# A change to a kernel

A Trainium2 kernel in raw Bass. Each change is traced through the code before it is run; then its result is given, and at the end why.

## The inputs

From the reference program:

~~~python
D_MODEL = 1024
BATCH = 1
SEQ = 256
DEPTH = 1
DEC_BATCH = 8
DEC_SEQ = 16
PAST_LEN = 128
CHUNK = 64
D_RNN = D_MODEL
N_LRU_BLOCKS = 16
LRU_BLOCK = D_RNN // N_LRU_BLOCKS
CONV_WIDTH = 4
LRU_C = 8.0
MLP_CHUNK = 128
N_MLP_GROUPS = 4
MLP_GROUP_DIM = D_MODEL // 8
D_MLP = N_MLP_GROUPS * MLP_GROUP_DIM
SPLITS = (D_RNN, 2 * D_RNN, 2 * D_RNN + D_MLP, 2 * D_RNN + 2 * D_MLP, 2 * D_RNN + 2 * D_MLP + D_MODEL)
N_IN = 2 * D_RNN + 2 * D_MLP + 2 * D_MODEL
N_EXPERTS = 32
TOP_K = 4
D_EXPERT = D_MODEL
SWIGLU_LIMIT = 7.0
SWIGLU_ALPHA = 1.702
MOE_BLOCK = 128
RMS_EPS = 1e-6
LN_EPS = 1e-5
kernel_name = "hawk_gmlp_moe_streaming_step"
_drawn_inputs = setup_inputs
def setup_inputs(seed: int = 0) -> dict:
    key = jax.random.key(seed)
    ks = iter(jax.random.split(key, 40))
    def nrm(shape, scale):
        return jax.random.normal(next(ks), shape, jnp.float32) * scale
    u_a = jax.random.uniform(next(ks), (DEPTH, D_RNN), jnp.float32, minval=0.9, maxval=0.999)
    return {
        "x_prompt": nrm((BATCH, SEQ, D_MODEL), 1.0),
        "x_sample": nrm((DEC_BATCH, DEC_SEQ, D_MODEL), 1.0),
        "state_conv": nrm((DEPTH, DEC_BATCH, CONV_WIDTH - 1, D_RNN), 1.0),
        "state_h": nrm((DEPTH, DEC_BATCH, D_RNN), 0.5),
        "norm1_g": 1.0 + nrm((DEPTH, D_MODEL), 0.02),
        "w_in": nrm((DEPTH, D_MODEL, N_IN), D_MODEL ** -0.5),
        "conv_w": nrm((DEPTH, CONV_WIDTH, D_RNN), CONV_WIDTH ** -0.5),
        "conv_b": nrm((DEPTH, D_RNN), 0.01),
        "w_rg": nrm((DEPTH, N_LRU_BLOCKS, LRU_BLOCK, LRU_BLOCK), LRU_BLOCK ** -0.5),
        "b_rg": nrm((DEPTH, D_RNN), 0.01),
        "w_ig": nrm((DEPTH, N_LRU_BLOCKS, LRU_BLOCK, LRU_BLOCK), LRU_BLOCK ** -0.5),
        "b_ig": nrm((DEPTH, D_RNN), 0.01),
        "lru_lambda": jnp.log(u_a) - jnp.log1p(-u_a),
        "ln_v_g": 1.0 + nrm((DEPTH, D_MLP), 0.02),
        "ln_v_b": nrm((DEPTH, D_MLP), 0.01),
        "w_s": nrm((DEPTH, N_MLP_GROUPS, MLP_CHUNK, MLP_CHUNK), MLP_CHUNK ** -0.5),
        "b_s": 1.0 + nrm((DEPTH, N_MLP_GROUPS, MLP_CHUNK), 0.1),
        "w_proj_a": nrm((DEPTH, D_RNN, D_MODEL), D_RNN ** -0.5),
        "w_proj_b": nrm((DEPTH, D_MLP, D_MODEL), D_MLP ** -0.5),
        "w_out": nrm((DEPTH, D_MODEL, D_MODEL), D_MODEL ** -0.5),
        "norm2_g": 1.0 + nrm((DEPTH, D_MODEL), 0.02),
        "w_router": nrm((DEPTH, D_MODEL, N_EXPERTS), D_MODEL ** -0.5),
        "b_router": nrm((DEPTH, N_EXPERTS), 0.01),
        "w_gate_up": nrm((DEPTH, N_EXPERTS, D_MODEL, 2 * D_EXPERT), D_MODEL ** -0.5),
        "b_gate_up": nrm((DEPTH, N_EXPERTS, 2 * D_EXPERT), 0.01),
        "w_down": nrm((DEPTH, N_EXPERTS, D_EXPERT, D_MODEL), D_EXPERT ** -0.5),
        "b_down": nrm((DEPTH, N_EXPERTS, D_MODEL), 0.01),
        "final_norm_g": 1.0 + nrm((D_MODEL,), 0.02),
    }
def setup_inputs(seed=0):
    import zlib
    import numpy as np
    out = dict(_drawn_inputs(seed))
    spreads = {}
    factors = {'b_rg': 23.801,
     'b_ig': 15.854,
     'ln_v_g': 2.831,
     'ln_v_b': 4.607,
     'b_gate_up': 8.0,
     'b_down': 8.0,
     'final_norm_g': 9.685}
    for name, (base, spread) in spreads.items():
        noise = np.random.default_rng([zlib.crc32(name.encode()), seed]).standard_normal(out[name].shape)
        drawn = base * np.exp(spread * noise) if base else spread * noise
        out[name] = __import__('jax').numpy.asarray(drawn.astype(out[name].dtype))
    for name, factor in factors.items():
        out[name] = (out[name] * factor).astype(out[name].dtype)
    return out
~~~

## The kernel

This version passes the check below. Parts that the changes do not touch are left out, as marked.

~~~python
from contextlib import ExitStack
import concourse.bass as bass
from concourse import mybir
ALU = mybir.AluOpType
ACT = mybir.ActivationFunctionType
F32 = mybir.dt.float32
F32R = mybir.dt.float32r
BF16 = mybir.dt.bfloat16
I32 = mybir.dt.int32
U32 = mybir.dt.uint32
AX_X = mybir.AxisListType.X
P = 128
D = 1024
CB = D // P
# ... lines 15 to 17 left out
TT = T // P
# ... lines 19 to 23 left out
NE = 32
# ... lines 25 to 28 left out
UC = 512
MIX_RING = 2
MIX_SPLIT = 3
SLOTS = 64
RING_AT = (65536, 73728, 81920, 90112, 155648, 163840, 49152, 57344, 0, 24576, 8192, 32768, 16384, 40960, 139264, 147456)
RINGS = len(RING_AT)
# ... lines 35 to 50 left out
OVER_STEP = 2 * SLOTS
OVER_SLOTS = tuple((LOADS[LAST] + m_) % RINGS for m_ in range(EXP_U))
OVER_ROWS = 5
OVER_GROUP = 8
OVER_GROUPS = -(-(T * TOPK // (SLOTS + 1)) // OVER_GROUP)
OVER_N = OVER_GROUP * OVER_GROUPS + 1
COMBINE_BANKS = (4, 6, 4)
def strips(shape):
    w = NE if shape is WIDE else SLOTS
    owner = [x for width, x in shape for _ in range(width // w)]
    return [(w * i, w, x) for i, x in enumerate(owner)]
FAR = 1000.0
G1_R, CBIAS_R, BRG_R, BIG_R, LAM_R, CONVW_R = 0, 8, 16, 24, 32, 40
N2_R = CONVW_R + CW * CB
ROWS = N2_R + CB
LOGIT_BANKS = (4, 5, 7)
POS_BANKS, COUNT_BANK = (4, 5, 1), 0
def hawk_gmlp_moe_streaming_step(
    nc, x_prompt, x_sample, state_conv, state_h, norm1_g, w_in, conv_w, conv_b, w_rg, b_rg, w_ig, b_ig,
    lru_lambda, ln_v_g, ln_v_b, w_s, b_s, w_proj_a, w_proj_b, w_out, norm2_g, w_router, b_router,
    w_gate_up, b_gate_up, w_down, b_down, final_norm_g,
    y_prompt, y_sample, new_conv_prompt, new_h_prompt, new_conv_sample, new_h_sample, new_v_sample,
):
    base = (nc.sbuf_base + 31) // 32 * 32
    with ExitStack() as ctx:
        def at(name, offset, shape, dt=F32):
            return nc.alloc_sbuf_tensor_at(name, shape, dt, offset=base + offset)
        def sem(name):
            return ctx.enter_context(nc.semaphore(name))
        split_h = at("split_h", 0, [P, MIX_SPLIT, KB, UC], F32R)
        split_l = at("split_l", 24576, [P, MIX_SPLIT, KB, UC], F32R)
        raw = at("raw", 49152, [P, MIX_RING, KB, UC])
        wexp = [at(f"wexp{i}", offset, [P, 2 * D]) for i, offset in enumerate(RING_AT)]
# ... lines 84 to 95 left out
        xt = at("xt", 102400, [P, CB, P])
        g1 = at("g1", 106496, [P, 2, UC])
        u1 = at("u1", 110592, [P, 2, UC])
# ... lines 99 to 107 left out
        bias_hl = at("bias_hl", 114688, [2 * NE, 2 * D], F32R)
# ... lines 109 to 113 left out
        pos_q = at("pos_q", 180224, [P, TT, NE])
# ... lines 115 to 118 left out
        sel = at("sel", 174592, [2 * NE, P], F32R)
        gtab = at("gtab", 175104, [P, TT, NE, 2])
        gcol = at("gcol", 175872, [P, TT, 2, 2])
        tg = at("tg", 175936, [P, 2])
        gate_now = at("gate_now", 175968, [P, 1])
        pick = at("pick", 186880, [P, TT, P])
# ... lines 125 to 138 left out
        ident = at("ident", 210432, [P, P])
        iota_s = at("iota_s", 209920, [P, P])
        cols = at("cols", 210944, [P, N2_R])
        tri = at("tri", 211232, [P, P], BF16)
# ... lines 143 to 145 left out
        over_f = at("over_f", 100544, [1, OVER_N])
        gat = at("gat", 100736, [P, TT, NE])
        h0 = small[:, 0:64].rearrange("p (c b) -> p c b", b=ST)
        st8 = small[:, 64:128]
# ... lines 150 to 155 stand in the diff
        brb = at("brb", 101984, [P, NE])
        lg = at("lg", 106496, [P, TT, NE])
        lgr = at("lgr", 106880, [P, TT, NE])
        mx = at("mx", 107264, [P, TT, 8])
        ex = at("ex", 107392, [P, TT, NE])
        logits_q = at("logits_q", 107776, [P, T])
        mask = at("mask", 112128, [P, TT, NE], BF16)
        iota_p = at("iota_p", 98432, [P, P])
        gat_t = at("gat_t", 201728, [3 * NE, T], F32R)
        gat3 = at("gat3", 203264, [P, TT, 3, NE])
# ... lines 166 to 175 left out
        xn2 = at("xn2", 126976, [P, TT, D])
        squares = at("squares", 201728, [P, D])
        squares3 = at("squares3", 126976, [P, 2, UC])
# ... lines 179 to 182 left out
        n2c = small[:, 256:264]
        ps = ctx.enter_context(nc.psum_tensor("ps", [P, 8, 512], F32))
        x_loaded, rows_loaded = [sem(f"x_loaded{t}") for t in range(TT)], sem("rows_loaded")
        lruw_loaded, ws_loaded, ln_loaded = sem("lruw_loaded"), sem("ws_loaded"), sem("ln_loaded")
        late_loaded, y_loaded, bias_loaded = sem("late_loaded"), sem("y_loaded"), sem("bias_loaded")
        fnb_loaded = sem("fnb_loaded")
        mix_landed = [sem(f"mix_landed{i}") for i in range(MIX_RING)]
        exp_landed = [sem(f"exp_landed{i}") for i in range(RINGS)]
        high_done, low_done, unit_used = sem("high_done"), sem("low_done"), sem("unit_used")
        const_ready, pool_step, dve_step = sem("const_ready"), sem("pool_step"), sem("dve_step")
        zeroed = sem("zeroed")
        squared, rstd_in, rstd_out, xs_ready = sem("squared"), sem("rstd_in"), sem("rstd_out"), sem("xs_ready")
        rows_turned, rows_copied, xs_turned, xn_high, xn_ready = (
            sem("rows_turned"), sem("rows_copied"), sem("xs_turned"), sem("xn_high"), sem("xn_ready"))
        lam_in, lam_exp, lam_ln_in, lam_ln, lam_ready = (
            sem("lam_in"), sem("lam_exp"), sem("lam_ln_in"), sem("lam_ln"), sem("lam_ready"))
        z_ready, z_evac, conv_done = sem("z_ready"), sem("z_evac"), sem("conv_done")
        gates_mm, gates_read, decay_ready, mult_in, mult_ready, lru_ready, scanned = (
            sem("gates_mm"), sem("gates_read"), sem("decay_ready"), sem("mult_in"), sem("mult_ready"),
            sem("lru_ready"), sem("scanned"))
        vmix_read = sem("vmix_read")
        v_mm, v_read, ln_in, ln_out, v_ready = sem("v_mm"), sem("v_read"), sem("ln_in"), sem("ln_out"), sem("v_ready")
        ws_turned, ws_ready, vmix_mm, yb_ready = sem("ws_turned"), sem("ws_ready"), sem("vmix_mm"), sem("yb_ready")
        pb_mm, pb_read, pa_mm, mrg_ready, wo_mm, y_ready = (
            sem("pb_mm"), sem("pb_read"), sem("pa_mm"), sem("mrg_ready"), sem("wo_mm"), sem("y_ready"))
        st_packed, st_turned, st_ready = sem("st_packed"), sem("st_turned"), sem("st_ready")
        sq2, r2_in, r2_out, xn2_ready, y_turned, yt_ready, wr_loaded, wr_ready = (
            sem("sq2"), sem("r2_in"), sem("r2_out"), sem("xn2_ready"), sem("y_turned"), sem("yt_ready"),
            sem("wr_loaded"), sem("wr_ready"))
        logits_mm, top_ready, top_exp, mask_ready, pos_mm, post_mm, gat3_ready, gtab_ready = (
            sem("logits_mm"), sem("top_ready"), sem("top_exp"), sem("mask_ready"), sem("pos_mm"),
            sem("post_mm"), sem("gat3_ready"), sem("gtab_ready"))
        quarters_mm, quarters_ready = sem("quarters_mm"), sem("quarters_ready")
        gat_ready = sem("gat_ready")
        pick_ready, pick_used, sel_ready, sel_used = (
            sem("pick_ready"), sem("pick_used"), sem("sel_ready"), sem("sel_used"))
        order_ready, table_ready, column_ready, column_seen = (
            sem("order_ready"), sem("table_ready"), sem("column_ready"), sem("column_seen"))
        gathered, xt_ready, tg_ready, pick_tg_ready, out_ready, combined, y_added, gcol_ready = (
            sem("gathered"), sem("xt_ready"), sem("tg_ready"), sem("pick_tg_ready"), sem("out_ready"), sem("combined"),
            sem("y_added"), sem("gcol_ready"))
        wexp_used, gu_mm, clipped, up_clipped, silu_done, act_ready, act_turned, act_t_high, act_t_low = (
            sem("wexp_used"), sem("gu_mm"), sem("clipped"), sem("up_clipped"), sem("silu_done"), sem("act_ready"),
# ... lines 226 to 231 stand in the diff
            sem("sq3"), sem("r3_in"), sem("r3_out"), [sem(f"out_final{t}") for t in range(TT)], sem("stored"))
        def halves(w):
            return w.rearrange("o (h j p) n -> (o h) p j n", j=KB, p=P)
        win, wpa, wpb, wout = halves(w_in), halves(w_proj_a), halves(w_proj_b), halves(w_out)
        wgu = w_gate_up.rearrange("o e (k p) n -> (o e) k p n", p=P)
        wdn = w_down.rearrange("o e (m p k) n -> (o e) m p (k n)", k=2, p=P)
        def mix_unit(n):
            if n < PB_U:
                c = IN_CHUNKS[n // 2]
                return win[n % 2][:, :, c * UC:(c + 1) * UC]
            if n < PA_U:
                c = n - PB_U
                return wpb[0][:, :, c * UC:(c + 1) * UC]
            w, m = (wpa, n - PA_U) if n < WO_U else (wout, n - WO_U)
            return w[m % 2][:, :, m // 2 * UC:(m // 2 + 1) * UC]
# ... lines 247 to 250 left out
        def exp_slot(unit):
            return wexp[unit % RINGS][:]
        def wait_part(eng, ready, parts, k, i, unit):
            if i < parts - 1:
                eng.wait_ge(ready, (parts - 1) * k + i + 1)
            else:
                eng.wait_ge(unit_used, unit + 1)
# ... lines 258 to 260 left out
        def _(sp):
# ... lines 262 to 271 left out
            for n in range(MIX_U):
# ... lines 273 to 275 left out
                if n == PA_U:
                    sp.wait_ge(v_ready, 1)
                    sp.dma_start(new_v_sample.rearrange("o b s d -> (o b s) d"), v[:, 2, :]).then_inc(stored, 16)
# ... lines 279 to 282 left out
            sp.wait_ge(stored, 16)
# ... lines 284 to 297 left out
            sp.dma_start(new_conv_prompt.rearrange("o b k d -> (o b k) d"), state_out[0:3, :]).then_inc(stored, 16)
            sp.dma_start(new_conv_sample.rearrange("o b k d -> (o b k) d"), state_out[3:27, :]).then_inc(stored, 16)
            sp.dma_start(new_h_prompt.rearrange("o b d -> (o b) d"), state_out[27:28, :]).then_inc(stored, 16)
            sp.dma_start(new_h_sample.rearrange("o b d -> (o b) d"), state_out[28:36, :]).then_inc(stored, 16)
# ... lines 302 to 307 left out
            for n in range(RINGS, 2 * EXP_U):
                sp.wait_ge(wexp_used, n - RINGS + 1)
                sp.dma_start(exp_slot(n), exp_unit(n % 2, n // 2)).then_inc(exp_landed[n % RINGS], 16)
            sp.wait_ge(order_ready, 1)
            def load_pass(unit, later, ids, ring):
                for n in range(EXP_U * len(ids)):
                    m, x = n // len(ids), n % len(ids)
                    sp.wait_ge(wexp_used, later + (unit + n - ring(n) + 1))
                    sp.dma_start(exp_slot(unit + n), exp_unit(ids[x], m)).then_inc(exp_landed[(unit + n) % RINGS], 16)
# ... lines 317 to 329 left out
            for t, dst in ((0, y_prompt[:, 0:P, :].rearrange("o p d -> (o p) d")), (1, y_prompt[:, P:2 * P, :].rearrange("o p d -> (o p) d")),
                           (2, y_sample.rearrange("b s d -> (b s) d"))):
                sp.wait_ge(out_final[t], 1)
                sp.dma_start(dst, y[:, t, :]).then_inc(stored, 16)
            sp.wait_ge(stored, 8 * 16)
        @block.gpsimd
        def _(pool):
            step = [0]
            def link(ins):
                step[0] += 1
                ins.then_inc(pool_step, 1)
                pool.wait_ge(pool_step, step[0])
            link(pool.memset(ident[:], 0.0))
            pool.affine_select(out=ident[:], in_=ident[:], compare_op=ALU.not_equal, fill=1.0, base=0,
                               pattern=[[-1, P]], channel_multiplier=1).then_inc(const_ready, 1)
            pool.memset(lruw[:], 0.0).then_inc(zeroed, 1)
            pool.memset(ws_raw[:, 1], 0.0).then_inc(zeroed, 1)
            pool.memset(xpad[:, :, 0:CW - 1], 0.0).then_inc(const_ready, 1)
# ... lines 348 to 356 left out
            pool.dma_start(lng[:], ln_v_g.broadcast_to([P, DM])).then_inc(ln_loaded, 16)
            pool.dma_start(lnb[:], ln_v_b.broadcast_to([P, DM])).then_inc(ln_loaded, 16)
            pool.dma_start(bsb[:], b_s.broadcast_to([P, MG, P])).then_inc(ln_loaded, 16)
            link(pool.memset(tri[:], 1.0))
            link(pool.affine_select(out=tri[:], in_=tri[:], compare_op=ALU.is_gt, fill=0.0, base=0,
                                    pattern=[[1, P]], channel_multiplier=-1))
            link(pool.memset(ones_b[:], 1.0))
            for k in range(2):
                pool.wait_ge(ws_ready, k + 1)
                pool.affine_select(out=wst[:, k], in_=wst[:, k], compare_op=ALU.is_ge, fill=0.0, base=0,
                                   pattern=[[0, MG], [1, P]], channel_multiplier=-1).then_inc(const_ready, 1)
# ... lines 368 to 377 left out
            pool.affine_select(out=onehot[:], in_=onehot[:], compare_op=ALU.not_equal, fill=1.0, base=-3 * NE,
                               pattern=[[-1, NE]], channel_multiplier=1).then_inc(const_ready, 1)
            pool.dma_start(brb[:], b_router.broadcast_to([P, NE])).then_inc(late_loaded, 16)
            pool.wait_ge(gates_mm, 4)
            pool.dma_start(fnb[:], final_norm_g.rearrange("(o d) -> o d", o=1).broadcast_to([P, D])).then_inc(fnb_loaded, 16)
            pool.wait_ge(unit_used, PA_U)
            for k in range(2):
                pool.dma_start(bias_raw[k * NE:(k + 1) * NE, :], b_gate_up.rearrange("o e n -> (o e) n")).then_inc(bias_loaded, 16)
            pool.wait_ge(mrg_ready, CB)
            pool.dma_start(wr[:], w_router.rearrange("o (c p) e -> p (o c) e", p=P)).then_inc(wr_loaded, 16)
# ... lines 388 to 393 stand in the diff
                      allow_small_or_imprecise_dtypes=True).then_inc(const_ready, 1)
            def picks(it, shape):
                pool.wait_ge(column_ready, it)
                pool.sem_inc(column_seen, 1)
                for t in range(TT):
                    s0 = 0
                    for width, x in shape:
                        i_ = pool.tensor_scalar(pick[:, t, s0:s0 + width], iota_p[:, 0:width], pos_e[:, t, x:x + 1], None, ALU.is_equal)
                        s0 += width
                i_.then_inc(pick_ready, 1)
# ... lines 404 to 406 left out
            def two_columns(it, a, b):
                pool.wait_ge(pick_used, it)
                pool.tensor_copy(pos_e[:, :, 0:1], pos_q[:, :, bass.ds(a, 1)])
                pool.tensor_copy(pos_e[:, :, 1:2], pos_q[:, :, bass.ds(b, 1)]).then_inc(column_ready, 1)
            def gates_and_bias(it, a, b, split):
                pool.tensor_copy(gcol[:, :, 0:1, :], gtab[:, :, bass.ds(a, 1), :])
                pool.tensor_copy(gcol[:, :, 1:2, :], gtab[:, :, bass.ds(b, 1), :]).then_inc(gcol_ready, 1)
                pool.wait_ge(sel_used, it)
                pool.tensor_copy(sel[:, 0:split], onehot[0:2 * NE, bass.ds(a, 1)].broadcast_to([2 * NE, split]))
                pool.tensor_copy(sel[:, split:P], onehot[0:2 * NE, bass.ds(b, 1)].broadcast_to([2 * NE, P - split])).then_inc(sel_ready, 1)
            def prepare(it, unit):
                ranks, shape = UNITS[unit]
# ... lines 419 to 421 left out
                else:
                    one_column(it, pos_q, ids[0])
                picks(it, shape)
                gates_and_bias(it, ids[0], ids[-1], min(shape[0][0], 96))
            pool.tensor_copy(sel[:].rearrange("p (x s) -> p x s", x=2), onehot[0:2 * NE, 0:2].unsqueeze(2).broadcast_to([2 * NE, 2, SLOTS])).then_inc(sel_ready, 1)
            pool.wait_ge(gtab_ready, 1)
            pool.tensor_copy(gcol[:], gtab[:, :, 0:2, :]).then_inc(gcol_ready, 1)
# ... lines 429 to 433 left out
            with pool.Fori(0, OVER_GROUPS) as a:
                with pool.If(a < groups_on):
                    for b in range(OVER_GROUP):
# ... lines 437 to 441 left out
                        gates_and_bias(it, e, e, SLOTS)
# ... lines 443 to 445 left out
        def _(act):
            def high(n):
# ... lines 448 to 450 left out
                act.activation(split_h[:, n % MIX_SPLIT], raw[:, n % MIX_RING], ACT.Copy).then_inc(high_done, 1)
# ... lines 452 to 459 left out
            for c in range(CB):
                act.wait_ge(xs_turned, c + 1)
                act.activation(act_h[:, c, :], ps[:, c, 0:T], ACT.Identity, scale=cols[:, G1_R + c:G1_R + c + 1]).then_inc(xn_high, 1)
# ... lines 463 to 480 left out
            def sigmoids(hf):
                for k, (dst, r) in enumerate(((lru_r, BRG_R), (lru_i, BIG_R))):
                    act.wait_ge(gates_mm, 2 * hf + k + 1)
                    for b in range(4):
                        bank = 4 * (1 - k) + b
# ... lines 486 to 488 left out
                        i_ = act.activation(dst[:, b], ps[:, bank, 0:T], ACT.Sigmoid, bias=cols[:, col:col + 1])
                    i_.then_inc(gates_read, 1)
            def decays(hf):
                act.wait_ge(lam_ready, 1)
                act.wait_ge(gates_read, 2 * hf + 1)
                for b in range(4):
                    act.activation(lru_a[:, b], lru_r[:, b], ACT.Exp, scale=st8[:, 48 + 4 * hf + b:49 + 4 * hf + b])
                for b in range(4):
                    i_ = act.activation(lru_r[:, b], lru_r[:, b], ACT.Tanh, scale=st8[:, 56 + 4 * hf + b:57 + 4 * hf + b])
# ... lines 498 to 519 left out
            act.preload_act_table(ACT.Sqrt)
            def square(k, t):
# ... lines 522 to 525 left out
                act.activation(squares[:, UC * (n % 2):UC * (n % 2) + UC], y[:, t, UC * k:UC * k + UC], ACT.Square,
                               accum_out=rt[:, 48 + n:49 + n]).then_inc(sq2, 1)
            def evacuate_turned(k, t):
                act.wait_ge(y_turned, TT * k + t + 1)
                act.activation(yt[:, 4 * k:4 * k + 4, t * P:(t + 1) * P],
                               ps[:, 4 + t, :].rearrange("p (c t) -> p c t", t=P), ACT.Copy).then_inc(yt_ready, 1)
            def normalise(t):
                act.activation(xn2[:, t, :], y[:, t, :], ACT.Copy, scale=rt[:, 8 + t:9 + t]).then_inc(xn2_ready, 1)
# ... lines 534 to 542 left out
            evacuate_turned(1, 1)
            act.wait_ge(quarters_mm, 1)
            act.activation(logits_q[:], ps[:, 3, 0:T], ACT.Copy).then_inc(quarters_ready, 1)
            act.wait_ge(unit_used, MIX_U)
# ... lines 547 to 555 stand in the diff
            act.wait_ge(top_ready, TT)
# ... lines 557 to 563 stand in the diff
                    for c in range(4):
                        i_ = act.activation(xt[:, 4 * k + c, :], ps[:, 4 + k, c * P:(c + 1) * P], ACT.Copy, scale=n2c[:, 4 * k + c:4 * k + c + 1])
                    i_.then_inc(xt_ready, 1)
            def experts_pass(it, used, loads, last):
                for j in range(2):
                    act.wait_ge(clipped, it * 2 + (j + 1))
                    act.activation(g1[:, j], g1[:, j], ACT.Silu, scale=ALPHA).then_inc(silu_done, 1)
                if last:
                    act.preload_act_table(ACT.Sqrt)
                else:
                    evacuate_tokens(it + 1, (0,))
                act.wait_ge(act_turned, it * 2 + 1)
                act.activation(act_t[:, 0:4, :].rearrange("p c s -> p (c s)"), ps[:, 0, :], ACT.Copy).then_inc(act_t_high, 1)
                if not last:
                    evacuate_tokens(it + 1, (1,))
                act.wait_ge(gate_ready, it + 1)
                if last:
                    for c in range(2):
                        act.wait_ge(last_mm, c + 1)
                        act.activation(out_h[:, UC * c:UC * c + UC], ps[:, 6 + c, :], ACT.Copy, scale=gate_now[:, 0:1]).then_inc(last_high, 1)
                    return
# ... lines 585 to 591 stand in the diff
            groups_on = act.value_load(cnt_i[0:1, 0:1], min_val=0, max_val=OVER_GROUPS)
            with act.Fori(0, OVER_GROUPS) as a:
                with act.If(a < groups_on):
                    for b in range(OVER_GROUP):
# ... lines 596 to 598 left out
            for n in range(2 * TT):
# ... lines 600 to 603 left out
                act.activation(squares3[:, n % 2], y[:, t, UC * c:UC * c + UC], ACT.Square, accum_out=rt[:, 32 + n:33 + n]).then_inc(sq3, 1)
# ... lines 605 to 608 left out
        def _(dve):
            step = [0]
            def link(ins):
                step[0] += 1
                ins.then_inc(dve_step, 1)
                dve.wait_ge(dve_step, step[0])
# ... lines 615 to 619 left out
            link(dve.tensor_scalar(st8[:, 4:4 + TT], st8[:, 0:TT], 1.0 / D, RMS_EPS, ALU.mult, ALU.add))
# ... lines 621 to 626 left out
            dve.tensor_copy(n2c, ps[:, 0, N2_R:ROWS])
# ... lines 628 to 649 left out
            dve.tensor_scalar(one, st8[:, 24:32], 1.0, None, ALU.add).then_inc(lam_ln_in, 1)
# ... lines 651 to 672 left out
            def lru(hf):
                cs = slice(4 * hf, 4 * hf + 4)
# ... lines 675 to 692 left out
                dve.tensor_copy(pack[:, cs, 28:36], xc[:, cs, SEQ:T].rearrange("p c (b s) -> p c b s", s=SF)[:, :, :, SF - 1]).then_inc(st_packed, 1)
                link(dve.tensor_tensor(ga[:, cs], xc[:, cs], ga[:, cs], ALU.mult))
            def lru_split(hf):
                cs = slice(4 * hf, 4 * hf + 4)
                dve.wait_ge(unit_used, PB_U)
                link(dve.tensor_copy(act_h[:, cs], ga[:, cs]))
                dve.tensor_tensor(act_l[:, cs], ga[:, cs], act_h[:, cs].bitcast(F32), ALU.subtract).then_inc(lru_ready, 1)
# ... lines 700 to 717 left out
            dve.tensor_tensor(v[:], v[:], lnb[:].unsqueeze(1).broadcast_to([P, TT, DM]), ALU.add).then_inc(v_ready, 1)
# ... lines 719 to 729 left out
            for c in range(NZ):
# ... lines 731 to 738 left out
                if c == 2:
                    dve.wait_ge(z_evac, 4 + 8)
                    dve.wait_ge(const_ready, 2)
# ... lines 742 to 760 left out
            for k in range(2):
                for b in range(4):
# ... lines 763 to 767 left out
                    link(dve.tensor_tensor(gate_a[:, c, :], gate_a[:, c, :], gate_b[:, c, :], ALU.add))
# ... lines 769 to 773 left out
            link(dve.tensor_copy(bias_hl[:], bias_raw[:]))
            dve.tensor_tensor(bias_hl[NE:2 * NE, :], bias_raw[NE:2 * NE, :], bias_hl[NE:2 * NE, :].bitcast(F32), ALU.subtract)
            def add_mix(k, t):
                wait_part(dve, wo_mm, TT, k, t, WO_U + 2 * k + 1)
                dve.tensor_tensor(y[:, t, UC * k:UC * k + UC], y[:, t, UC * k:UC * k + UC], ps[:, 4 * (1 - k) + t, :],
                                  ALU.add).then_inc(y_ready, 1)
            def mean_square(ts, squared_parts, done):
                n, m = ts.start, ts.stop
                dve.wait_ge(sq2, squared_parts)
                link(dve.tensor_tensor(rt[:, n:m], rt[:, 48 + n:48 + m], rt[:, 48 + TT + n:48 + TT + m], ALU.add))
                link(dve.tensor_scalar(rt[:, 4 + n:4 + m], rt[:, n:m], 1.0 / D, RMS_EPS, ALU.mult, ALU.add))
                dve.reciprocal(rt[:, 4 + n:4 + m], rt[:, 4 + n:4 + m]).then_inc(r2_in, 1)
            def top_four(t):
                dve.wait_ge(r2_out, 1 if t < 2 else 2)
                dve.wait_ge(logits_mm, t + 1)
                link(dve.scalar_tensor_tensor(out=lg[:, t], in0=ps[:, LOGIT_BANKS[t], 0:NE], scalar=rt[:, 8 + t:9 + t], in1=brb[:],
                                              op0=ALU.mult, op1=ALU.add))
# ... lines 791 to 793 left out
                dve.tensor_tensor(mask[:, t], lg[:, t], lgr[:, t], ALU.not_equal).then_inc(mask_ready, 1)
# ... lines 795 to 803 left out
            dve.tensor_tensor(wr[:], wr[:], n2c.unsqueeze(2).broadcast_to([P, CB, NE]), ALU.mult).then_inc(wr_ready, 1)
            dve.wait_ge(late_loaded, 4 * 16)
            link(dve.tensor_copy(bdn_hl[:], bdn[:]))
            link(dve.tensor_tensor(bdn_hl[NE:2 * NE, :], bdn[NE:2 * NE, :], bdn_hl[NE:2 * NE, :].bitcast(F32), ALU.subtract))
            add_mix(1, 0)
            add_mix(1, 1)
            mean_square(slice(0, 2), TT + 2, 1)
# ... lines 811 to 833 stand in the diff
            link(dve.tensor_tensor(ex[:], ex[:], mask[:], ALU.mult))
            link(dve.tensor_reduce(rt[:, 20:20 + TT], ex[:], AX_X, ALU.add))
            link(dve.reciprocal(rt[:, 24:24 + TT], rt[:, 20:20 + TT]))
            link(dve.tensor_tensor(gat[:], ex[:], rt[:, 24:24 + TT].unsqueeze(2).broadcast_to([P, TT, NE]), ALU.mult))
            dve.tensor_scalar(gtab[:, :, :, 0], gat[:], 1.0 / ALPHA, None, ALU.mult).then_inc(gtab_ready, 1)
            dve.tensor_copy(gat3[:], gat[:].unsqueeze(2).broadcast_to([P, TT, 3, NE])).then_inc(gat3_ready, 1)
            def token_gates(it, split, first=False):
                dve.wait_ge(pick_used, it + 1)
# ... lines 842 to 850 stand in the diff
            dve.wait_ge(post_mm, 1)
            link(dve.tensor_copy(gat_t[:], ps[0:3 * NE, 6, 0:T]))
            dve.tensor_tensor(gat_t[2 * NE:3 * NE, :], ps[2 * NE:3 * NE, 6, 0:T], gat_t[2 * NE:3 * NE, :].bitcast(F32),
                              ALU.subtract).then_inc(gat_ready, 1)
            link(dve.scalar_tensor_tensor(out=key[:], in0=iota_s[:, 0:NE], scalar=-1.0 / 64, in1=cnt[:], op0=ALU.mult, op1=ALU.add))
# ... lines 856 to 858 left out
            link(dve.tensor_tensor(larger[:], key[:].unsqueeze(1).broadcast_to([P, NE, NE]),
                                   key[:].unsqueeze(2).broadcast_to([P, NE, NE]), ALU.is_gt))
            link(dve.tensor_reduce(rank[:], larger[:], AX_X, ALU.add))
            link(dve.tensor_tensor(ranked[:], rank[0:1].unsqueeze(1).broadcast_to([1, NE, NE]),
                                   iota_s[0:1, 0:NE].unsqueeze(2).broadcast_to([1, NE, NE]), ALU.is_equal))
            link(dve.tensor_tensor(ranked[:], ranked[:], iota_s[0:1, 0:NE].unsqueeze(1).broadcast_to([1, NE, NE]), ALU.mult))
            link(dve.tensor_reduce(order_f[:], ranked[:], AX_X, ALU.add))
            dve.tensor_copy(order_i[:], order_f[:]).then_inc(order_ready, 1)
            def over_counts():
                link(dve.memset(cap[:, 0], float(SLOTS)))
                for r, more in ((WIDE_RANK, 32), (SOLO_RANKS[0], 64), (SOLO_RANKS[1], 64), (NARROW_RANK, -32)):
                    link(dve.tensor_scalar(cap[:, 1], rank[:], float(r), float(more), ALU.is_equal, ALU.mult))
                    link(dve.tensor_tensor(cap[:, 0], cap[:, 0], cap[:, 1], ALU.add))
                for j in range(1, 3):
                    i_ = dve.tensor_scalar(cap[:, j], cap[:, 0], float(OVER_STEP * j), None, ALU.add)
                link(i_)
                for j in range(3):
                    i_ = dve.tensor_tensor(pos_o[:, :, 1 + j * NE:1 + (j + 1) * NE], pos_q[:],
                                           cap[:, j].unsqueeze(1).broadcast_to([P, TT, NE]), ALU.subtract)
                dve.memset(pos_o[:, :, 0:1], -FAR)
                dve.memset(over_v[:], 1.0)
                link(dve.tensor_tensor(found[:], cnt[0:1].unsqueeze(1).broadcast_to([1, 3, NE]), cap[0:1], ALU.is_gt))
                flat_found = found[:].rearrange("p j e -> p (j e)")
                link(dve.tensor_tensor_scan(over_v[:], over_v[:], flat_found, 0.0, ALU.mult, ALU.add))
                link(dve.scalar_tensor_tensor(out=groups[:], in0=iota_s[0:1, 0:OVER_GROUPS], scalar=float(OVER_GROUP),
                                              in1=over_v[0:1, 3 * NE - 1:3 * NE].broadcast_to([1, OVER_GROUPS]),
                                              op0=ALU.mult, op1=ALU.is_lt))
                link(dve.tensor_reduce(group_n[:], groups[:], AX_X, ALU.add))
                dve.tensor_copy(cnt_i[:], group_n[:])
                link(dve.tensor_tensor(flat_found, flat_found, over_v[:], ALU.mult))
            def over_tables(row):
                    flat_found = found[:].rearrange("p j e -> p (j e)")
                    for dst, idx in ((over_q, iota_s[0:1, 1:3 * NE + 1].unsqueeze(1).broadcast_to([1, OVER_ROWS, 3 * NE])),
                                     (over_e, iota_s[0:1, 0:NE].unsqueeze(1).broadcast_to([1, OVER_ROWS * 3, NE]))):
                        link(dve.tensor_tensor(over_eq[:], flat_found.unsqueeze(1).broadcast_to([1, OVER_ROWS, 3 * NE]),
                                               iota_s[0:1, row + 1:row + OVER_ROWS + 1].unsqueeze(2).broadcast_to([1, OVER_ROWS, 3 * NE]), ALU.is_equal))
                        flat = over_eq[:] if dst is over_q else over_eq[:].rearrange("p n (j e) -> p (n j) e", e=NE)
                        link(dve.tensor_tensor(flat, flat, idx, ALU.mult))
                        link(dve.tensor_reduce(over_f[0:1, row:row + OVER_ROWS], over_eq[:], AX_X, ALU.add))
# ... lines 898 to 902 left out
            def add_to_tokens(it, t):
                dve.wait_ge(combined, it * TT + (t + 1))
                b = COMBINE_BANKS[t]
                dve.tensor_tensor(y[:, t, :], y[:, t, :], ps[:, b:b + 2, :].rearrange("p a b -> p (a b)"), ALU.add).then_inc(y_added, 1)
            def experts_pass(it, used, loads, split, table_row=None):
# ... lines 908 to 911 left out
                for j in range(2):
# ... lines 913 to 920 left out
                    dve.scalar_tensor_tensor(out=u1[:, j], in0=u1[:, j], scalar=1.0, in1=g1[:, j],
                                             op0=ALU.add, op1=ALU.mult).then_inc(act_ready, 1)
                dve.wait_ge(act_turned, it * 2 + 2)
                dve.tensor_copy(act_t[:, 4:8, :].rearrange("p c s -> p (c s)"), ps[:, 1, :]).then_inc(act_t_low, 1)
                dve.wait_ge(tg_ready, it + 1)
                dve.tensor_scalar(pick_tg[:], iota_t[:], tg[:, 1:2], None, ALU.is_equal).then_inc(pick_tg_ready, 1)
                dve.tensor_copy(gate_now[:], tg[:, 0:1]).then_inc(gate_ready, 1)
                if not split:
                    dve.wait_ge(gate_ready, it + 1)
                    for c in range(2):
                        dve.wait_ge(last_high, c + 1)
                        dve.scalar_tensor_tensor(out=out_l[:, UC * c:UC * c + UC], in0=ps[:, 6 + c, :], scalar=gate_now[:, 0:1],
                                                 in1=out_h[:, UC * c:UC * c + UC].bitcast(F32), op0=ALU.mult, op1=ALU.subtract).then_inc(last_low, 1)
# ... lines 934 to 953 left out
            for n in range(2 * TT):
                c, t = n // TT, n % TT
                dve.wait_ge(last_combined, n + 1)
                dve.tensor_tensor(y[:, t, UC * c:UC * c + UC], y[:, t, UC * c:UC * c + UC], ps[:, 2 * t + c, :], ALU.add).then_inc(last_added, 1)
# ... lines 958 to 969 left out
        def _(pe):
# ... lines 971 to 974 left out
            pe.wait_ge(const_ready, 1)
# ... lines 976 to 1047 left out
            pe.wait_ge(const_ready, 4)
# ... lines 1049 to 1083 left out
            def turn_tokens(k, t):
# ... lines 1085 to 1087 left out
                for c in range(4):
                    i_ = pe.transpose(ps[:, 4 + t, c * P:(c + 1) * P], y[:, t, UC * k + c * P:UC * k + (c + 1) * P], ident[:])
# ... lines 1090 to 1098 left out
            for c in range(CB):
                i_ = pe.transpose(ps[0:36, 4 * (c // 4) + 3, (c % 4) * P:(c % 4 + 1) * P], pack[:, c, :], ident[:])
# ... lines 1101 to 1119 left out
            pe.wait_ge(quarters_ready, 1)
            pe.wait_ge(const_ready, 5)
            for t in range(TT):
                i_ = pe.matmul(ps[:, LOGIT_BANKS[t], 0:NE], logits_q[:, t * P:(t + 1) * P], onehot[:], start=True, stop=t < 2)
# ... lines 1124 to 1144 stand in the diff
                    for t in range(TT):
                        i_ = pe.matmul(ps[:, 4 + c // 4, c % 4 * P:(c % 4 + 1) * P], xn2[:, t, c * P:(c + 1) * P],
# ... lines 1147 to 1156 stand in the diff
                for k in range(2):
                    o = ps[:, COMBINE_BANKS[t] + k, :]
                    pe.matmul(o, pick_tg[:, t * P:(t + 1) * P], out_h[:, UC * k:UC * k + UC], start=True, stop=False)
                    i_ = pe.matmul(o, pick_tg[:, t * P:(t + 1) * P], out_l[:, UC * k:UC * k + UC], start=False, stop=True)
                i_.then_inc(combined, 1)
            def down_bias(t):
                for k in range(2):
                    i_ = pe.matmul(ps[:, COMBINE_BANKS[t] + k, :], gat_t[:, t * P:(t + 1) * P], bdn_hl[:, UC * k:UC * k + UC], start=True, stop=True)
                i_.then_inc(combined, 1)
            def add_up(it, first, tiles):
                if first:
# ... lines 1168 to 1172 left out
                for t in tiles:
                    if t == 2:
                        pe.wait_ge(y_added, it * TT + 1)
                    if first:
# ... lines 1177 to 1179 left out
            def turn(it, j):
                pe.wait_ge(act_ready, it * 2 + (j + 1))
                for c in range(4):
                    rows_ = u1[:, j, 2 * P * (c // 2):2 * P * (c // 2 + 1)].rearrange("p (q k) -> p k q", k=2)[:, c % 2, :]
                    i_ = pe.transpose(ps[:, j, c * P:(c + 1) * P], rows_, ident[:])
                i_.then_inc(act_turned, 1)
            def experts_pass(it, unit, later, experts, shape, first, last):
# ... lines 1187 to 1208 stand in the diff
                        add_up(it, first, (2,))
                if not last:
                    pe.wait_ge(y_added, it * TT + TT)
                    gather(it + 1)
                turn(it, 0)
                turn(it, 1)
                if not last:
                    token_gates(it + 1)
                pe.wait_ge(act_t_high, it + 1)
                pe.wait_ge(act_t_low, it + 1)
                for m in range(CB // 2):
                    for x in range(experts):
                        landed(experts * (CB + m) + x)
# ... lines 1222 to 1224 left out
                    for kk, c in steps:
                        k = 2 * m + kk
                        for s0, w, x in strips(shape):
                            i_ = pe.matmul(ps[s0:s0 + w, 6 + c, :], act_t[:, k, s0:s0 + w],
                                           wexp[(unit + experts * (CB + m) + x) % RINGS][:, D * kk + UC * c:D * kk + UC * c + UC],
                                           start=k == 0, stop=k == CB - 1)
                        if last and k == CB - 1:
# ... lines 1232 to 1243 stand in the diff
            groups_on = pe.value_load(cnt_i[0:1, 0:1], min_val=0, max_val=OVER_GROUPS)
            with pe.Fori(0, OVER_GROUPS) as a:
                with pe.If(a < groups_on):
                    for b in range(OVER_GROUP):
# ... lines 1248 to 1253 left out
            for c in range(2):
                pe.wait_ge(last_low, c + 1)
                for t in range(TT):
                    o = ps[:, 2 * t + c, :]
                    pe.matmul(o, pick_tg[:, t * P:(t + 1) * P], out_h[:, UC * c:UC * c + UC], start=True, stop=False)
                    pe.matmul(o, pick_tg[:, t * P:(t + 1) * P], out_l[:, UC * c:UC * c + UC], start=False, stop=True).then_inc(last_combined, 1)
# ... lines 1260 to 1281 left out
~~~

## The check

Each version is built for the chip and then run in the instruction-level simulator with its race detector on. The run must end, and the outputs must be finite and agree with the reference within bounds. A version can fail by a data race, a semaphore race, a deadlock, NaN or inf, wrong values, a read of memory that it has not written, or a refusal by the build. The simulator fills memory that was never written with NaN and refuses most reads of bytes that still belong to an earlier tile.

## Change 1, to the kernel above

~~~diff
--- before.py
+++ after.py
@@ -150,6 +150,7 @@
         pack = at("pack", 100352, [P, CB, 36])
         ones_b = at("ones_b", 101504, [P, P], BF16)
         onehot = at("onehot", 101760, [P, NE])
+        zero_b = at("zero_b", 98944, [P, UC], BF16)
         cnt_i = at("cnt_i", 101888, [1, 1], I32)
         slot_p = at("slot_p", 101920, [P, 1])
         pos_e = at("pos_e", 102112, [P, TT, 2])
@@ -226,6 +227,7 @@
             sem("act_turned"), sem("act_t_high"), sem("act_t_low"))
         out_high, gate_ready = sem("out_high"), sem("gate_ready")
         r3_mean = sem("r3_mean")
+        pick_early, xt_first, gates_first = sem("pick_early"), sem("xt_first"), sem("gates_first")
         last_mm, last_high, last_low, last_combined, last_added = (
             sem("last_mm"), sem("last_high"), sem("last_low"), sem("last_combined"), sem("last_added"))
         sq3, r3_in, r3_out, out_final, stored = (
@@ -388,6 +390,7 @@
             for k in range(3):
                 pool.dma_start(bdn[k * NE:(k + 1) * NE, :], b_down.rearrange("o e n -> (o e) n")).then_inc(late_loaded, 16)
             pool.wait_ge(const_ready, 5)
+            link(pool.memset(zero_b[:], 0.0))
             link(pool.iota(iota_p[:], pattern=[[1, P]], base=int(FAR), channel_multiplier=0, allow_small_or_imprecise_dtypes=True))
             link(pool.iota(iota_t[:], pattern=[[1, T]], base=0, channel_multiplier=0, allow_small_or_imprecise_dtypes=True))
             pool.iota(gtab[:, :, :, 1], pattern=[[P, TT], [0, NE]], base=0, channel_multiplier=1,
@@ -547,9 +550,9 @@
             act.wait_ge(r2_out, 1)
             normalise(0)
             square(1, 2)
+            normalise(1)
             act.wait_ge(r2_in, 2)
             act.activation(rt[:, 10:11], rt[:, 6:7], ACT.Sqrt).then_inc(r2_out, 1)
-            normalise(1)
             act.wait_ge(r2_out, 2)
             normalise(2)
             act.preload_act_table(ACT.Exp)
@@ -557,7 +560,6 @@
             for t in range(TT):
                 i_ = act.activation(ex[:, t], lg[:, t], ACT.Exp, bias=rt[:, 16 + t:17 + t])
             i_.then_inc(top_exp, 1)
-            act.preload_act_table(ACT.Silu)
             def evacuate_tokens(it, halves_):
                 for k in halves_:
                     act.wait_ge(gathered, it * 2 + (k + 1))
@@ -585,7 +587,11 @@
                 act.wait_ge(wexp_used, used + EXP_U * loads)
                 act.activation(out_h[:], ps[:, 6:8, :].rearrange("p a b -> p (a b)"), ACT.Copy, scale=gate_now[:, 0:1]).then_inc(out_high, 1)
             act.wait_ge(stored, 5 * 16)
-            evacuate_tokens(0, (0, 1))
+            act.wait_ge(gathered, 2)
+            for c in range(4, CB):
+                i_ = act.activation(xt[:, c, :], ps[:, 3, (c - 4) * P:(c - 3) * P], ACT.Copy, scale=n2c[:, c:c + 1])
+            i_.then_inc(xt_ready, 2)
+            act.preload_act_table(ACT.Silu)
             for it in range(LAST):
                 experts_pass(it, LOADS[it], len(UNITS[it][0]), False)
             act.wait_ge(table_ready, 1)
@@ -811,23 +817,28 @@
             top_four(0)
             top_four(1)
             add_mix(1, 2)
+            def positions(t):
+                dve.wait_ge(pos_mm, t + 1)
+                dve.wait_ge(mask_ready, t + 1)
+                link(dve.scalar_tensor_tensor(out=pos_q[:, t], in0=mask[:, t], scalar=FAR, in1=ps[:, POS_BANKS[t], P:P + NE],
+                                              op0=ALU.mult, op1=ALU.add))
+                return dve.tensor_tensor(pick[:, t].rearrange("p (x s) -> p x s", x=2), iota_p[:, 0:SLOTS].unsqueeze(1).broadcast_to([P, 2, SLOTS]),
+                                         pos_q[:, t, 0:2].unsqueeze(2).broadcast_to([P, 2, SLOTS]), ALU.is_equal)
+            dve.wait_ge(const_ready, 6)
+            positions(0).then_inc(pick_early, 1)
+            positions(1).then_inc(pick_early, 1)
             for half in range(2):
                 dve.wait_ge(y_turned, 2 * TT)
                 dve.tensor_copy(yt[:, 4 + 2 * half:6 + 2 * half, 2 * P:3 * P],
                                 ps[:, 6, 256 * half:256 * half + 256].rearrange("p (c t) -> p c t", t=P)).then_inc(yt_ready, 1)
             mean_square(slice(2, 3), 2 * TT, 2)
             top_four(2)
-            dve.wait_ge(const_ready, 6)
-            for t in range(TT):
-                dve.wait_ge(pos_mm, t + 1)
-                dve.wait_ge(mask_ready, t + 1)
-                i_ = dve.scalar_tensor_tensor(out=pos_q[:, t], in0=mask[:, t], scalar=FAR, in1=ps[:, POS_BANKS[t], P:P + NE],
-                                              op0=ALU.mult, op1=ALU.add)
-            link(i_)
-            for t in range(TT):
-                i_ = dve.tensor_tensor(pick[:, t].rearrange("p (x s) -> p x s", x=2), iota_p[:, 0:SLOTS].unsqueeze(1).broadcast_to([P, 2, SLOTS]),
-                                       pos_q[:, t, 0:2].unsqueeze(2).broadcast_to([P, 2, SLOTS]), ALU.is_equal)
-            i_.then_inc(pick_ready, 1)
+            positions(2).then_inc(pick_ready, 1)
+            dve.wait_ge(stored, 5 * 16)
+            dve.wait_ge(gathered, 1)
+            for c in range(4):
+                i_ = dve.tensor_scalar(xt[:, c, :], ps[:, 2, c * P:(c + 1) * P], n2c[:, c:c + 1], None, ALU.mult)
+            i_.then_inc(xt_first, 1)
             dve.wait_ge(pos_mm, TT + 1)
             dve.tensor_copy(cnt[:], ps[:, COUNT_BANK, P:P + NE])
             dve.wait_ge(top_exp, 1)
@@ -842,9 +853,10 @@
                 if not first:
                     dve.wait_ge(pick_tg_ready, it)
                     dve.wait_ge(gate_ready, it)
-                dve.tensor_copy(tg[:, 1:2], ps[:, 2, 1:2])
-                dve.tensor_copy(tg[0:split, 0:1], ps[0:split, 2, 0:1])
-                dve.tensor_copy(tg[split:P, 0:1], ps[split:P, 2, 2:3]).then_inc(tg_ready, 1)
+                b = 7 if first else 2
+                dve.tensor_copy(tg[:, 1:2], ps[:, b, 1:2])
+                dve.tensor_copy(tg[0:split, 0:1], ps[0:split, b, 0:1])
+                dve.tensor_copy(tg[split:P, 0:1], ps[split:P, b, 2:3]).then_inc(tg_ready, 1)
             def split_of(unit):
                 return 96 if UNITS[unit][1] is WIDE else SLOTS
             token_gates(0, SLOTS, True)
@@ -1124,21 +1136,41 @@
                 if t < 2:
                     i_.then_inc(logits_mm, 1)
             mix_tokens(1, 1, 2, range(2, 4))
+            def count_before(s_):
+                pe.wait_ge(mask_ready, s_ + 1)
+                for t in range(s_, TT):
+                    i_ = pe.matmul(ps[:, POS_BANKS[t], P:P + NE], tri[:] if s_ == t else ones_b[:], mask[:, s_, :], start=s_ == 0, stop=s_ == t)
+                    if t == s_:
+                        i_.then_inc(pos_mm, 1)
+                return pe.matmul(ps[:, COUNT_BANK, P:P + NE], ones_b[:], mask[:, s_, :], start=s_ == 0, stop=s_ == TT - 1)
+            def first_tokens(t, cs):
+                pe.wait_ge(xn2_ready, t + 1)
+                if t < 2:
+                    pe.wait_ge(pick_early, t + 1)
+                else:
+                    pe.wait_ge(pick_ready, 1)
+                for c in cs:
+                    i_ = pe.matmul(ps[:, 2 + c // 4, c % 4 * P:(c % 4 + 1) * P], xn2[:, t, c * P:(c + 1) * P], pick[:, t],
+                                   start=False, stop=t == TT - 1)
+                    if t == TT - 1 and c % 4 == 3:
+                        i_.then_inc(gathered, 1)
+            count_before(0)
+            count_before(1)
             turn_tokens(1, 2)
+            pe.wait_ge(const_ready, 6)
+            for b in (2, 3):
+                pe.matmul(ps[:, b, :], ones_b[:], zero_b[:], start=True, stop=False)
+            first_tokens(0, range(0, 3))
             for c in range(4):
                 if c % 2 == 0:
                     pe.wait_ge(yt_ready, TT + 3 + c // 2)
                 i_ = pe.matmul(ps[:, LOGIT_BANKS[2], 0:NE], yt[:, 4 + c, 2 * P:3 * P], wr[:, 4 + c, :], start=False, stop=c == 3)
             i_.then_inc(logits_mm, 1)
-            for s_ in range(TT):
-                pe.wait_ge(mask_ready, s_ + 1)
-                for t in range(s_, TT):
-                    i_ = pe.matmul(ps[:, POS_BANKS[t], P:P + NE], tri[:] if s_ == t else ones_b[:], mask[:, s_, :], start=s_ == 0, stop=s_ == t)
-                    if t == s_:
-                        i_.then_inc(pos_mm, 1)
-                i_ = pe.matmul(ps[:, COUNT_BANK, P:P + NE], ones_b[:], mask[:, s_, :], start=s_ == 0, stop=s_ == TT - 1)
-            i_.then_inc(pos_mm, 1)
-            pe.wait_ge(xn2_ready, TT)
+            first_tokens(0, range(3, 8))
+            first_tokens(1, range(0, 1))
+            count_before(2).then_inc(pos_mm, 1)
+            first_tokens(1, range(1, 8))
+            first_tokens(2, range(0, 8))
             def gather(it):
                 pe.wait_ge(pick_ready, it + 1)
                 for c in range(CB):
@@ -1147,10 +1179,10 @@
                                        pick[:, t], start=t == 0, stop=t == TT - 1)
                     if c % 4 == 3:
                         i_.then_inc(gathered, 1)
-            def token_gates(it):
+            def token_gates(it, bank=2):
                 pe.wait_ge(gcol_ready, it + 1)
                 for t in range(TT):
-                    i_ = pe.matmul(ps[:, 2, 0:4], pick[:, t], gcol[:, t].rearrange("p x k -> p (x k)"),
+                    i_ = pe.matmul(ps[:, bank, 0:4], pick[:, t], gcol[:, t].rearrange("p x k -> p (x k)"),
                                    start=t == 0, stop=t == TT - 1)
                 i_.then_inc(pick_used, 1)
             def combine(it, t):
@@ -1187,22 +1219,36 @@
                 def landed(n):
                     slot, turn_ = (unit + n) % RINGS, (unit + n) // RINGS + 1
                     pe.wait_ge(exp_landed[slot], later * 16 + 16 * turn_ if later is not None and slot in OVER_SLOTS else 16 * turn_)
-                pe.wait_ge(tg_ready, it + 1)
-                pe.wait_ge(sel_ready, it + 1)
-                for b in range(4):
-                    i_ = pe.matmul(ps[:, b, :], sel[:], bias_hl[:, UC * b:UC * b + UC], start=True, stop=False)
-                i_.then_inc(sel_used, 1)
-                pe.wait_ge(xt_ready, it * 2 + 2)
+                if first:
+                    pe.wait_ge(xt_first, 1)
+                else:
+                    pe.wait_ge(tg_ready, it + 1)
+                    pe.wait_ge(xt_ready, it * 2 + 2)
                 for k in range(CB):
                     for x in range(experts):
                         landed(experts * k + x)
+                    if first and k == 4:
+                        pe.wait_ge(xt_ready, 2)
                     for b in (0, 2, 1, 3):
+                        if first and k == 0 and b == 3:
+                            pe.wait_ge(xt_ready, 2)
                         for s0, w, x in strips(shape):
                             i_ = pe.matmul(ps[s0:s0 + w, b, :], xt[:, k, s0:s0 + w],
-                                           wexp[(unit + experts * k + x) % RINGS][:, UC * b:UC * b + UC], start=False, stop=k == CB - 1)
+                                           wexp[(unit + experts * k + x) % RINGS][:, UC * b:UC * b + UC], start=k == 0, stop=k == CB - 1)
                         if k == CB - 1 and b == 2:
                             i_.then_inc(gu_mm, 1)
                     i_.then_inc(wexp_used, experts)
+                    if k == 0:
+                        pe.wait_ge(sel_ready, it + 1)
+                        for b in range(4):
+                            i_ = pe.matmul(ps[:, b, :], sel[:], bias_hl[:, UC * b:UC * b + UC], start=False, stop=False)
+                        i_.then_inc(sel_used, 1)
+                        if first:
+                            token_gates(0, 7)
+                            pe.wait_ge(gat3_ready, 1)
+                            for t in range(TT):
+                                i_ = pe.transpose(ps[0:3 * NE, 6, t * P:(t + 1) * P], gat3[:, t].rearrange("p k e -> p (k e)"), ident[:])
+                            i_.then_inc(post_mm, 1)
                     if k == 1:
                         add_up(it, first, (0, 1))
                     if k == 3:
@@ -1232,12 +1278,6 @@
                             i_.then_inc(last_mm, 1)
                     if not last or m < CB // 2 - 1:
                         i_.then_inc(wexp_used, experts)
-            gather(0)
-            token_gates(0)
-            pe.wait_ge(gat3_ready, 1)
-            for t in range(TT):
-                i_ = pe.transpose(ps[0:3 * NE, 6, t * P:(t + 1) * P], gat3[:, t].rearrange("p k e -> p (k e)"), ident[:])
-            i_.then_inc(post_mm, 1)
             for it in range(LAST):
                 experts_pass(it, LOADS[it], None, len(UNITS[it][0]), UNITS[it][1], it == 0, False)
             pe.wait_ge(table_ready, 1)
~~~

### Trace

1. Hunks in order.
- `zero_b` is new: bytes 98944 to 99968, BF16.
- Semaphores `pick_early`, `xt_first`, `gates_first` are new; the last has no use in the printed lines.
- Pool adds a linked memset of `zero_b` ahead of `iota_p`.
- ACT runs `normalise(1)` before the `r2_in` 2 wait, and the Silu preload moves later.
- ACT evacuates only `xt` columns 4..7, from bank 3, and adds 2 to `xt_ready`.
- DVE gets `positions(t)` (banks 4, 5, 1; `pos_q`, `pick`) and evacuates `xt` 0..3 from bank 2, with `xt_first`.
- DVE `token_gates` reads bank 7 on the first call.
- PE splits the counting into `count_before(s)` and gathers through `first_tokens` into banks 2 and 3 over a zero matmul.
- PE `token_gates` takes a bank.
- PE's expert pass starts its groups at k = 0, adds the bias afterwards, and at its head waits on `xt_first` alone for the first unit.
- The block `gather(0)`, `token_gates(0)` and the `gat3` transposes is removed; the last two go inside k = 0.

2. Is `zero_b` clear of its neighbours? `iota_p` is 98432 + 512 = 98944, so it ends where `zero_b` begins. `pack` starts at 100352. Ring slot 90112 ends at 98304. Some tensor placements are left out, so only these neighbours can be checked. The writer is Pool's memset, linked before the `gtab` iota that raises `const_ready` to 6. PE waits `const_ready` 6 before reading it. Both matmul operands are BF16.

3. Does ACT's earlier `normalise(1)` have its scale? It reads `rt[:, 9:10]`. `mean_square(slice(0, 2))` covers tiles 0 and 1, and `act.wait_ge(r2_out, 1)` stands above. `top_four(1)` waits for the same value, 1, before it reads that column. This one is covered.

4. `count_before(0)`: PE waits `mask_ready` 1, then writes columns 128:160 of bank 4 (t = 0), bank 5 (t = 1), bank 1 (t = 2), and then of bank 0. Who may still be using these banks?
- Banks 0 and 1 held the output projection for k = 1, read by `add_mix(1, 0)` and `add_mix(1, 1)`. Both precede `top_four(0)` on DVE.
- Bank 4's logits are read in `top_four(0)`, before its mask.
- Bank 5's logits are read by `top_four(1)`: `in0=ps[:, LOGIT_BANKS[t], 0:NE]` with t = 1. That runs after the increment that releases PE.

5. Does anything hold PE's bank 5 matmul behind that read? Before the change, the counting stood after PE's `yt_ready` waits of TT + 3 and TT + 4, whose increments DVE issues after `top_four(1)`. Now it stands before `turn_tokens(1, 2)`, and its only wait is `mask_ready` 1. The columns differ (0:32 against 128:160), but the Trainium skill's PSUM page says a TensorE write and a VectorE read in one bank and quadrant collide even at disjoint columns. This pair is unordered.

6. `first_tokens` on banks 2 and 3. Bank 2 was read by `add_mix(1, 2)`; the wait lines of `turn_tokens` are left out, but DVE's `yt_ready` path and the `pick_early` 1 wait both follow that add. The zero matmul, however, precedes those waits and rests on `turn_tokens`' unseen wait, so it stays undecided. Bank 3 was last read for `logits_q`, and `quarters_ready` 1 is waited earlier on PE. With the bits set by the zero matmul, `start=False` for t = 0, 1, 2 accumulates onto zero in each 128-column block.

7. Can the new order deadlock? Going round once:
- DVE `positions(0)` needs `pos_mm` 1, from `count_before(0)`; `positions(1)` needs 2, from `count_before(1)`, which needs `mask_ready` 2, already given by then.
- PE's first three gathers need `xn2_ready` 1 and `pick_early` 1, and neither depends on later PE work.
- `logits_mm` 3 then lets `top_four(2)` go, `mask_ready` 3 lets `count_before(2)` go, which makes `pos_mm` 3 and then 4. `positions(2)` gives `pick_ready` 1, and the last gathers give `gathered` 1 and 2.
- DVE's `stored` 80 wait concerns stores that ACT already awaited before writing `xt`.
No cycle shows in the printed lines.

8. The first expert pass. Removed for `first`: `pe.wait_ge(tg_ready, it + 1)` at the head. What did that wait cover? `tg_ready` 1 comes from DVE `token_gates(0, SLOTS, True)`, which is after `dve.tensor_copy(cnt[:], ps[:, COUNT_BANK, P:P + NE])`. It therefore ordered PE's reuse of bank 0 behind DVE's read of the counts.

9. What covers that now? DVE's order is: the four multiplies from bank 2, `i_.then_inc(xt_first, 1)`, `dve.wait_ge(pos_mm, TT + 1)`, then the `cnt` copy from bank 0, columns 128:160. PE's order is: `pe.wait_ge(xt_first, 1)`, `landed(0)` and `landed(1)` (weight DMAs only), then b = 0, k = 0: `ps[s0:s0 + w, 0, :]` with `start=True` over all 512 columns. The `xt_ready` 2 wait comes only at b = 3. `xt_first` is incremented before the `cnt` copy, so it proves nothing about that read. `landed` does not involve DVE.

10. Thus the write overlaps the exact bytes of the count read, on partitions 0:64 and 64:128, with no semaphore between them. If PE wins, `cnt` holds gate products instead of counts, and the expert order and overflow counts follow from it. If they overlap, it is a bank collision as well. Unlike step 5, this needs no bank rule to be a race.

11. The other banks of that pass. Bank 2 was read by the multiplies that raise `xt_first`. Bank 1, `POS_BANKS[2]`, was read by `positions(2)`, before `xt_first`. Bank 3 is held by `pe.wait_ge(xt_ready, 2)`. Only bank 0 is left open.

12. The rest of the pass. The bias matmul with `start=False` adds after the k = 0 products, because the bits on all four quadrants are set. `token_gates(0, 7)` writes bank 7, whose logits `top_four(2)` read before `xt_first`. DVE reads bank 7 after `pick_used` 1. `post_mm` from bank 6 precedes `gat_ready`. For it = 1, PE waits `tg_ready` 2 and `xt_ready` 4: 2 come from the first evacuation and 2 from `evacuate_tokens(1, ...)`, so the counts agree.

13. Weighing. The clearest fault is the unordered pair on bank 0: the k = 0, b = 0 matmul of the first expert pass against DVE's `cnt` copy, overlapping in bytes and unordered on every schedule. Earlier in program order stands the bank 5 pair, `count_before(0)` against `top_four(1)`. Both are the same kind of fault. Wrong values would only be a consequence. The forecast is that the race detector reports a data race on PSUM.

Verdict before the run: it fails with a data race (chance of passing: 4 in 100).

### Result

The version failed with a data race.

~~~text
PsumBankConflict: PSUM bank conflict (core 0): PE WRITE(ps) and the earlier DVE READ(ps) both use PSUM bank 5, partitions 0-31, and nothing orders them: the earlier instruction is DVE instruction #247 and engine PE is only synchronized with DVE instructions through #245.
Prior Instruction I-6447 : DVE TensorScalarPtr wait:S[logits_mm]>=2 out=[dt.float32@lg_140_set+32:[[96, 128], [1, 32]]] in=[dt.float32@ps_set+2560:[[4096, 128], [1, 32]], dt.float32@small_127_set+201:[[320, 128], [1, 1]], dt.float32@brb_139_set:[[32, 128], [1, 32]]] op0=AluOpType.mult reverse0=False op1=AluOpType.add reverse1=False apply_transpose=False is_tensor_scalar_addr=False is_scalar_tensor_tensor=True is_tensor_tensor_scan=False negate_second_output=False  update:S[dve_step]++1
Current Instruction I-9030 :  PE Matmult out=[dt.float32@ps_set+2688:[[4096, 128], [1, 32]]] in=[dt.bfloat16@mask_145_set:[[96, 128], [1, 32]], dt.bfloat16@ones_b_133_set:[[128, 128], [1, 128]]] start_tensor_calc=True stop_tensor_calc=False tile_size=(128, 128) tile_position=(0, 0) 
~~~

## Trying a fix

Step 5 found it: DVE #247 is `top_four(1)` reading bank 5 (2560); PE I-9030 is `count_before(0)`, t = 1 (2688). PE needs `mask_ready` 2 before that write. Steps 8 to 10 name the same slip on bank 0: `cnt` must be copied before `xt_first`.

~~~diff
--- before.py
+++ after.py
@@ -835,4 +835,6 @@
             top_four(2)
             positions(2).then_inc(pick_ready, 1)
+            dve.wait_ge(pos_mm, TT + 1)
+            dve.tensor_copy(cnt[:], ps[:, COUNT_BANK, P:P + NE])
             dve.wait_ge(stored, 5 * 16)
             dve.wait_ge(gathered, 1)
@@ -840,6 +842,4 @@
                 i_ = dve.tensor_scalar(xt[:, c, :], ps[:, 2, c * P:(c + 1) * P], n2c[:, c:c + 1], None, ALU.mult)
             i_.then_inc(xt_first, 1)
-            dve.wait_ge(pos_mm, TT + 1)
-            dve.tensor_copy(cnt[:], ps[:, COUNT_BANK, P:P + NE])
             dve.wait_ge(top_exp, 1)
             link(dve.tensor_tensor(ex[:], ex[:], mask[:], ALU.mult))
@@ -1138,5 +1138,5 @@
             mix_tokens(1, 1, 2, range(2, 4))
             def count_before(s_):
-                pe.wait_ge(mask_ready, s_ + 1)
+                pe.wait_ge(mask_ready, max(s_ + 1, 2))
                 for t in range(s_, TT):
                     i_ = pe.matmul(ps[:, POS_BANKS[t], P:P + NE], tri[:] if s_ == t else ones_b[:], mask[:, s_, :], start=s_ == 0, stop=s_ == t)
~~~

`mask_ready` 2 follows both logit reads, and its producer needs only `logits_mm` 2, which PE has already issued, so no cycle arises. `pos_mm` 4 precedes the last gathers, and `xt_first` now also proves that the counts were read. The remaining risk lies in left-out lines: aliases of `pick`, `pos_q` and `zero_b`, the wait in `turn_tokens` ahead of the zero matmul, and the wait in `add_up`. A pass is likelier than not. Chance of passing: 77 in 100.

The patched version stopped with an error in the simulator.

~~~text
RuntimeError: I-9082: start=False matmul into ps outside an open accumulation group in that PSUM bank (none started, already stopped, or the data belongs to another group): missing start=True?
~~~

### A second try, on top of the first

The bank 5 report is gone, so that part of the first patch holds; a fault it hid now shows, and bank 0 is not yet tested. I-9082 is a `start=False` matmul with no open group in its bank. Counting on from I-9030 (`count_before(0)`, t = 1) likely gives `first_tokens(2, range(0, 8))`, c = 1. The zero matmul opens one group over each of banks 2 and 3. With t = 2, `stop=t == TT - 1` closes bank 2's group at c = 0, and c = 1, 2 and 3 follow with `start=False`; bank 3 repeats this after c = 4. Step 6 checked the sums, not the stops. A repair can stop each bank once, at its last matmul, c = 3 and c = 7. New starts would clear the bits of unfinished columns.

~~~diff
--- before.py
+++ after.py
@@ -1152,5 +1152,5 @@
                 for c in cs:
                     i_ = pe.matmul(ps[:, 2 + c // 4, c % 4 * P:(c % 4 + 1) * P], xn2[:, t, c * P:(c + 1) * P], pick[:, t],
-                                   start=False, stop=t == TT - 1)
+                                   start=False, stop=t == TT - 1 and c % 4 == 3)
                     if t == TT - 1 and c % 4 == 3:
                         i_.then_inc(gathered, 1)
~~~

Each bank's group now stays open until its last matmul, which is also the one that raises `gathered`, so DVE and ACT read closed groups. The values do not change. The main remaining risk is the bias matmul in the expert pass: `start=False` over 128 partitions whose groups were opened strip by strip. Strips that stop singly passed before the change, which suggests that partitions are followed separately. Left-out lines could still hide a race, but a pass is likelier. Chance of passing: 77 in 100.

The patched version passed the check.

The run confirms the single stop per bank and the unseen parts of steps 2 and 6 for the simulator; the patched version was not run on a chip. The wait for `mask_ready` 2 cures the reported collision. The second patch changes only the `stop` flag, so the pass bears out its reading of I-9082, but that patch only satisfies the simulator's account of accumulation groups. No run tested the `cnt` move alone. Waiting before the whole of `count_before(0)` also orders its bank 4 matmul behind `top_four(1)`, which is not needed; a wait before t = 1 would do. The first try says of `mask_ready` 2 that "its producer needs only `logits_mm` 2". In fact `top_four(1)` also waits for `r2_out` 1, but `top_four(0)` has already waited for the same value, so there is still no cycle.

## Why change 1 failed

In the passing kernel before the change, counting followed the `yt_ready` waits TT + 3 and TT + 4, which DVE serves after `top_four(1)`. The deciding rule is on the Trainium skill's PSUM page: a TensorE write and a VectorE read at once in one bank and quadrant collide even at disjoint columns. A chip running them together would raise `PSUM_COLLISION` and could read wrong data (not run).

The second fault has another rule: the simulator lets one accumulation group span the columns of a bank, so a stop on one column block ends the group for the others on the same partitions. By the same page, `last_mm` has no observable effect on hardware, so the early stop would not have changed the sums on a chip.

The trace in hindsight. The forecast was right, and step 5 decided it. Step 13 ranked bank 0 as clearer, but it also placed bank 5 earlier in program order, and that is what was reported.

The race on bank 0 follows from the printed waits, but no message shows it; the patched version lacks it because the `cnt` copy now precedes `xt_first`. Step 6 followed the written-bits and missed the early `stop`, which showed only once the first fault was gone. Steps 2 and 6 rested partly on left-out lines. The patched version keeps `zero_b`, the zero matmul and its place after `turn_tokens(1, 2)`, so its pass settles those doubts for the simulator only.

To carry over. When PE work moves ahead of waits on another engine's semaphore, list for each PSUM bank and quadrant it writes the last Vector or Scalar access there, read or write, at any columns, and check that a remaining wait orders the PE write after that access. When one start opens a bank for several column blocks on the same partitions, and the matmuls are issued as here, the simulator needs the stop on the last matmul into them.
